# A change to a kernel

A Trainium2 kernel in Tile. Each change is traced through the code before it is run; then its result is given, and at the end why.

## The inputs

From the reference program:

~~~python
D_MODEL = 1024
BATCH = 1
SEQ = 1024
DEPTH = 1
CHUNK = 64
Q_BLOCK = 128
SB_HEAD_DIM = 64
SB_HEADS = D_MODEL // 128
SB_WIDTH = SB_HEADS * SB_HEAD_DIM
SSM_WIDTH = D_MODEL // 2
SSM_GROUP = 16
SSM_GROUPS = SSM_WIDTH // SSM_GROUP
SSM_STATE = 64
N_MEM = 256
XA_HEADS = 4
XA_HEAD_DIM = D_MODEL // XA_HEADS
D_FF = 11 * D_MODEL // 4
CONV_WIDTH = 3
RMS_EPS = 1e-6
IN_WIDTH = 3 * SB_WIDTH + SSM_WIDTH + 2 * D_MODEL
kernel_name = "hybrid_stickbreak_s5_memxattn_convffn"
_drawn_inputs = setup_inputs
def setup_inputs(seed: int = 0) -> dict:
    key = jax.random.key(seed)
    ks = jax.random.split(key, 32)
    L, D, G, P, C = DEPTH, D_MODEL, SSM_GROUPS, SSM_STATE, SSM_GROUP
    gain = lambda k: 1.0 + _normal(k, (L, D), 0.05)
    return {
        "x": _normal(ks[0], (BATCH, SEQ, D), 1.0),
        "mem": _normal(ks[1], (BATCH, N_MEM, D), 1.0),
        "norm_mix_pre": gain(ks[2]),
        "norm_mix_post": gain(ks[3]),
        "w_in": _normal(ks[4], (L, D, IN_WIDTH), D ** -0.5),
        "b_gate": _normal(ks[5], (L, 2 * D), 0.01),
        "ssm_a_re": -0.5 + _normal(ks[6], (L, G, P), 0.01),
        "ssm_a_im": jnp.pi * jnp.arange(P, dtype=jnp.float32)[None, None, :] + _normal(ks[7], (L, G, P), 0.01),
        "ssm_log_dt": jax.random.uniform(ks[8], (L, G), jnp.float32, math.log(1e-3), math.log(1e-1)),
        "ssm_b_re": _normal(ks[9], (L, G, P, C), (2 * C) ** -0.5),
        "ssm_b_im": _normal(ks[10], (L, G, P, C), (2 * C) ** -0.5),
        "ssm_c_re": _normal(ks[11], (L, G, C, P), (2 * P) ** -0.5),
        "ssm_c_im": _normal(ks[12], (L, G, C, P), (2 * P) ** -0.5),
        "ssm_d": _normal(ks[13], (L, SSM_WIDTH), 1.0),
        "ssm_w_glu": _normal(ks[14], (L, SSM_WIDTH, SSM_WIDTH), SSM_WIDTH ** -0.5),
        "ssm_b_glu": _normal(ks[15], (L, SSM_WIDTH), 0.01),
        "w_branch_attn": _normal(ks[16], (L, SB_WIDTH, D), SB_WIDTH ** -0.5),
        "w_branch_ssm": _normal(ks[17], (L, SSM_WIDTH, D), SSM_WIDTH ** -0.5),
        "w_out": _normal(ks[18], (L, D, D), D ** -0.5),
        "norm_xa_pre": gain(ks[19]),
        "norm_xa_post": gain(ks[20]),
        "norm_mem": gain(ks[21]),
        "xa_wq": _normal(ks[22], (L, D, D), D ** -0.5),
        "xa_wk": _normal(ks[23], (L, D, D), D ** -0.5),
        "xa_wv": _normal(ks[24], (L, D, D), D ** -0.5),
        "xa_wo": _normal(ks[25], (L, D, D), D ** -0.5),
        "norm_ffn_pre": gain(ks[26]),
        "norm_ffn_post": gain(ks[27]),
        "ffn_w_up": _normal(ks[28], (L, D, 2 * D_FF), D ** -0.5),
        "ffn_conv_w": _normal(ks[29], (L, CONV_WIDTH, 2 * D_FF), CONV_WIDTH ** -0.5),
        "ffn_conv_b": _normal(ks[30], (L, 2 * D_FF), 0.01),
        "ffn_w_down": _normal(ks[31], (L, D_FF, D), D_FF ** -0.5),
    }
def setup_inputs(seed=0):
    import zlib
    import numpy as np
    out = dict(_drawn_inputs(seed))
    spreads = {}
    factors = {'b_gate': 8.0,
     'ssm_a_re': 64.0,
     'ssm_b_re': 3.708,
     'ssm_b_im': 3.676,
     'ssm_c_re': 3.647,
     'ssm_c_im': 3.682,
     'ssm_b_glu': 33.472,
     'ffn_conv_b': 7.978}
    for name, (base, spread) in spreads.items():
        noise = np.random.default_rng([zlib.crc32(name.encode()), seed]).standard_normal(out[name].shape)
        drawn = base * np.exp(spread * noise) if base else spread * noise
        out[name] = __import__('jax').numpy.asarray(drawn.astype(out[name].dtype))
    for name, factor in factors.items():
        out[name] = (out[name] * factor).astype(out[name].dtype)
    return out
~~~

## The kernel

This version passes the check below. Parts that the changes do not touch are left out, as marked.

~~~python
import math
from contextlib import ExitStack, contextmanager
import concourse.bass as bass
import concourse.tile as tile
from concourse import mybir
from concourse.masks import make_identity
from concourse._compat import with_exitstack
F32 = mybir.dt.float32
F32R = mybir.dt.float32r
BF16 = mybir.dt.bfloat16
AF = mybir.ActivationFunctionType
ALU = mybir.AluOpType
AX = mybir.AxisListType
PSUM = bass.MemoryType.PSUM
DRAM = bass.MemoryType.DRAM
P = 128
S = 1024
D = 1024
KT = D // P
NF = 22
EPS = 1e-6
NEG = -1e30
WS = 2
LATE = 4
EARLY_SSM = (10, 12, 14)
EARLY_ATT = ((15, 1), (3, 5), (7, 13), (2, 4, 6))
TWO_PI = 2.0 * math.pi
PI_CLAMP = 3.1415925
MAGIC = 12582912.0
# ... lines 30 to 32 left out
def bc(ap, axis, shape):
    return ap.unsqueeze(axis).to_broadcast(shape)
@with_exitstack
def kernel_body(ctx: ExitStack, tc: tile.TileContext, a: dict, out: bass.AP, dbg=None):
    nc = tc.nc
    V, G, C, T = nc.vector, nc.gpsimd, nc.scalar, nc.tensor
    dma = nc.sync.dma_start
    const = ctx.enter_context(tc.tile_pool(name="const", bufs=1, side="left"))
    wpool = ctx.enter_context(tc.tile_pool(name="wpool", bufs=3, side="left"))
    dpool = ctx.enter_context(tc.tile_pool(name="dpool", bufs=1, space=DRAM))
    ha = ctx.enter_context(tc.tile_pool(name="ha", bufs=4, side="left"))
    v_d = dpool.tile([S, 512], F32, name="v_d")
    os_d = dpool.tile([4, P, S], F32, name="os_d")
    oa_d = dpool.tile([4, P, S], F32, name="oa_d")
    g_d = dpool.tile([16, P, S], F32, name="g_d")
    mk_d = dpool.tile([P, KT, 256], F32, name="mk_d")
    mv_d = dpool.tile([P, 2, D], F32, name="mv_d")
    x1_d = dpool.tile([KT, P, D], F32, name="x1_d")
    x2_d = dpool.tile([KT, P, D], F32, name="x2_d")
    ident = const.tile([P, P], F32, name="ident")
    make_identity(nc, ident)
    identb = const.tile([P, P], BF16, name="identb")
    V.tensor_copy(identb, ident)
    maskb = const.tile([P, P], BF16, name="maskb")
# ... lines 57 to 61 left out
    zcol = const.tile([P, 1], F32, name="zcol")
    G.memset(zcol, 0.0)
    mhalf = const.tile([P, 1], F32, name="mhalf")
    G.memset(mhalf, -0.5)
    bgate = const.tile([P, 16], F32, name="bgate")
    bglu = const.tile([P, 4], F32, name="bglu")
    psum = {}
    @contextmanager
    def banks(**tags):
        outer = dict(psum)
        with tc.tile_pool(name="ps_" + "_".join(tags), bufs=1, space=PSUM, reuse_waits="tile") as pool:
            psum.clear()
            psum.update({t: (pool, w, n) for t, (w, n) in tags.items()})
            yield
        psum.clear()
        psum.update(outer)
    def ps(tag):
        pool, w, n = psum[tag]
        return pool.tile([P, w], F32, tag=tag, name="ps_" + tag, bufs=n)
    def four(tag):
        if psum[tag][1] == 512:
            return [ps(tag) for _ in range(4)]
        t = [ps(tag), ps(tag)]
        return [t[0][:, :512], t[0][:, 512:], t[1][:, :512], t[1][:, 512:]]
    class Halves:
        def __init__(self, tag):
            self.tag, self.rest = tag, []
        def __call__(self):
            if not self.rest:
                t = ps(self.tag)
                self.rest = [t[:, 512:], t[:, :512]]
            return self.rest.pop()
    def f(ap):
        return ap.bitcast(F32)
    def wload(src, n=1024, lo=None):
        ws = wpool.tile([P, 1024], F32, tag="ws", name="ws", bufs=WS)
        wl = wpool.tile([P, 1024], F32R, tag="wl", name="wl")
        wh = wpool.tile([P, 1024], F32R, tag="wh", name="wh")
        dma(ws[:, :n], src)
        C.copy(wh[:, :n], ws[:, :n])
        (lo or V).tensor_tensor(wl[:, :n], ws[:, :n], f(wh[:, :n]), op=ALU.subtract)
        return wh, wl
    def mm3(acc, sh, sl, mh, ml, first, last):
        T.matmul(acc, sh, mh, start=first, stop=False)
        T.matmul(acc, sh, ml, start=False, stop=False)
        T.matmul(acc, sl, mh, start=False, stop=last)
    def split(dh, dl, src, lo=None):
        C.copy(dh, src)
        (lo or V).tensor_tensor(dl, src, f(dh), op=ALU.subtract)
    def projT_steps(acc, w, nk, hsl):
        wh, wl = w
        for k in range(nk):
            mh, ml = hsl(k)
            mm3(acc, wh[:, k * P:(k + 1) * P], wl[:, k * P:(k + 1) * P], mh, ml, k == 0, k == nk - 1)
            yield
    def projT(acc, w, nk, hsl):
        drain(projT_steps(acc, w, nk, hsl))
    def projN_steps(acc, chunks, stat, lo=None):
        nch = len(chunks)
        for c, src in enumerate(chunks):
            wh, wl = wload(src, lo=lo)
            for k2 in range(2):
                k = 2 * c + k2
                for i in range(len(acc)):
                    sh, sl = stat(i, k)
                    mm3(acc[i], sh, sl, wh[:, k2 * 512:(k2 + 1) * 512], wl[:, k2 * 512:(k2 + 1) * 512],
                        k == 0, k == 2 * nch - 1)
                    yield
    def projN(acc, chunks, stat, lo=None):
        for _ in projN_steps(acc, chunks, stat, lo):
            pass
        return acc
    class Fill:
        def __init__(self, steps, count, slots):
            self.steps, self.rate, self.due = steps, count / slots, 0.0
        def __call__(self, slots=1):
            self.due += self.rate * slots
            while self.due >= 1.0:
                self.due -= 1.0
                next(self.steps, None)
    def pump(steps, n=1):
        for _ in range(n):
            next(steps, None)
    def drain(steps):
        for _ in steps:
            pass
    def rstd_of(pool, ss, two=False):
        r = pool.tile([P, 1], F32, tag="rstd", name="rstd", bufs=3)
        if two:
            V.tensor_tensor(r, ss[:, 0:1], ss[:, 1:2], op=ALU.add)
            V.tensor_scalar(r, r, 1.0 / D, EPS, op0=ALU.mult, op1=ALU.add)
        else:
            V.tensor_scalar(r, ss[:, 0:1], 1.0 / D, EPS, op0=ALU.mult, op1=ALU.add)
        o = pool.tile([P, 1], F32, tag="rstd2", name="rstd2", bufs=3)
        G.tensor_tensor(o, r, mhalf, op=ALU.pow)
        return o
    def norm_rows(pool, xt, xn, gain):
        ss = pool.tile([P, 2], F32, tag="ss", name="ss", bufs=3)
        C.activation(xn, xt, AF.Square, accum_out=ss[:, 0:1])
        r = rstd_of(pool, ss)
        V.scalar_tensor_tensor(xn, xt, r, gain, op0=ALU.mult, op1=ALU.mult)
    def rows_T(tag, xn, dst):
        for kk in range(2):
            tp = ps(tag)
            for k in range(4):
                T.transpose(tp[:, k * P:(k + 1) * P], xn[:, (4 * kk + k) * P:(4 * kk + k + 1) * P], ident)
            dh, dl = dst(kk)
            split(dh, dl, tp.rearrange("p (k t) -> p k t", k=4))
    def norm_T(pool, tag, xt, xn, gain, dst):
        norm_rows(pool, xt, xn, gain)
        rows_T(tag, xn, dst)
    def gain_row(pool, name):
        g = pool.tile([P, D], F32, tag=name, name=name, bufs=1)
        dma(g, a[name].partition_broadcast(P))
        return g
    hT = [[ha.tile([P, 4, S], F32R, tag="ha", name=f"hT{j}{kk}") for kk in range(2)] for j in range(2)]
    def h_hi(k, sl):
        return hT[0][k // 4][:, k % 4, sl]
    def h_lo(k, sl):
        return hT[1][k // 4][:, k % 4, sl]
    ra = ExitStack()
    ra.enter_context(banks(m=(512, 4), f=(512, 4)))
    pa = ra.enter_context(tc.tile_pool(name="pa", bufs=1, side="right"))
    r0 = ExitStack()
    p0 = r0.enter_context(tc.tile_pool(name="p0", bufs=1, side="right", reuse_waits="tile"))
    gpre = p0.tile([P, D], F32, name="gpre")
    dma(gpre, a["g_mix_pre"].partition_broadcast(P))
    for t in range(KT):
        xt = p0.tile([P, D], F32, tag="xt", name="xt", bufs=4)
        dma(xt, a["x"][t * P:(t + 1) * P, :])
        xn = p0.tile([P, D], F32, tag="xn", name="xn", bufs=2)
        norm_T(p0, "m", xt, xn, gpre,
               lambda kk: (hT[0][kk][:, :, t * P:(t + 1) * P], hT[1][kk][:, :, t * P:(t + 1) * P]))
    r0.close()
    def v_quad(qd, lo=None):
        acc = four("f")
        yield from projN_steps(acc, [a["w_in_N"][0, c] for c in range(4)],
                               lambda i, k: (h_hi(k, slice((4 * qd + i) * P, (4 * qd + i + 1) * P)),
                                             h_lo(k, slice((4 * qd + i) * P, (4 * qd + i + 1) * P))), lo=lo)
        for i in range(4):
            vt = pa.tile([P, 512], F32, tag="vt", name="vt", bufs=1)
            C.copy(vt, acc[i])
            dma(v_d[(4 * qd + i) * P:(4 * qd + i + 1) * P, :], vt)
    drain(v_quad(0))
    def gate_early(gi, pool, tag, bufs, lo=G):
        w = wload(a["w_in_T"][8 + gi], lo=lo)
        for h in range(2):
            sl = slice(h * 512, (h + 1) * 512)
            acc = ps("f")
            yield from projT_steps(acc, w, KT, lambda k, sl=sl: (h_hi(k, sl), h_lo(k, sl)))
            gt = pool.tile([P, 512], F32, tag=tag, name="glog", bufs=bufs)
            C.activation(gt, acc, AF.Identity, bias=bgate[:, gi:gi + 1])
            dma(g_d[gi][:, sl], gt)
    U = [pa.tile([P, 8, 8, 16], F32, tag="uy", name=f"U{i}", bufs=4) for i in range(4)]
    def u_half(uh):
        acc = projN(four("mf"[uh]), [a["w_in_N"][1, c] for c in range(4)],
                    lambda i, k: (h_hi(k, slice(4 * uh + i, S, 8)), h_lo(k, slice(4 * uh + i, S, 8))))
        for i in range(4):
            for q in range(4):
                (C.copy if q % 2 else V.tensor_copy)(U[q][:, :, 4 * uh + i, :], g3(acc[i])[:, 8 * q:8 * q + 8])
    def g3(ap):
        return ap.rearrange("p (g c) -> p g c", c=16)
    rp = ExitStack()
    pq = rp.enter_context(tc.tile_pool(name="pq", bufs=1, side="right", reuse_waits="tile"))
    dma(bgate, a["b_gate"])
    dma(bglu, a["b_glu"])
    sp = pq.tile([P, 3, 32], F32, name="sp")
    dma(sp, a["ssm_p"])
    sbc = pq.tile([P, 4, 512], F32, name="sbc")
    dma(sbc, a["ssm_bc"])
    a_re, a_im, ldt = sp[:, 0, :], sp[:, 1, :], sp[:, 2, :]
    ec = pq.tile([P, 32], F32, name="ec")
    G.memset(ec, math.e)
    sg = pq.tile([P, 1], F32, name="sg")
    G.memset(sg[0:64], -1.0)
    G.memset(sg[64:128], 1.0)
    def s32(name):
        return pq.tile([P, 32], F32, name=name)
    dt, xr, xr8, mag = s32("dt"), s32("xr"), s32("xr8"), s32("mag")
    rho = pa.tile([P, 32], F32, name="rho")
    G.tensor_tensor(dt, ec, ldt, op=ALU.pow)
    V.tensor_tensor(xr, a_re, dt, op=ALU.mult)
    V.tensor_scalar(xr8, xr, 8.0, None, op0=ALU.mult)
    G.tensor_tensor(mag, ec, xr, op=ALU.pow)
    G.tensor_tensor(rho, ec, xr8, op=ALU.pow)
    ang = pq.tile([P, 8, 32], F32, name="ang")
    V.tensor_tensor(ang[:, 0, :], a_im, dt, op=ALU.mult)
    for k in range(1, 8):
        V.tensor_scalar(ang[:, k, :], ang[:, 0, :], float(2 ** (k + 2)), None, op0=ALU.mult)
    nq = pq.tile([P, 8, 32], F32, name="nq")
    V.tensor_scalar(nq, ang, 1.0 / TWO_PI, None, op0=ALU.mult)
    V.tensor_scalar(nq, nq, MAGIC, None, op0=ALU.add)
    V.tensor_scalar(nq, nq, -MAGIC, None, op0=ALU.add)
    for cst in (CW1, CW2, CW3):
        V.scalar_tensor_tensor(ang, nq, -cst, ang, op0=ALU.mult, op1=ALU.add)
    V.tensor_scalar(ang, ang, PI_CLAMP, -PI_CLAMP, op0=ALU.min, op1=ALU.max)
    sn = pa.tile([P, 8, 32], F32, name="sn")
    cs = pa.tile([P, 8, 32], F32, name="cs")
# ... lines 260 to 263 left out
    pr = pa.tile([P, 32, 9], F32, name="pr")
    pi = pa.tile([P, 32, 9], F32, name="pi")
# ... lines 266 to 269 left out
    tw = pq.tile([P, 32, 4], F32, name="tw")
    for n in (1, 2, 4):
        sh = [P, 32, n]
        lo_, hi_ = slice(1, n + 1), slice(n + 1, 2 * n + 1)
        wr, wi = pr[:, :, n:n + 1].to_broadcast(sh), pi[:, :, n:n + 1].to_broadcast(sh)
        V.tensor_tensor(pr[:, :, hi_], pr[:, :, lo_], wr, op=ALU.mult)
# ... lines 276 to 281 left out
    ni = pi[:, :, 1]
    V.tensor_scalar(nr, pr[:, :, 1], -1.0, None, op0=ALU.add)
    V.tensor_tensor(den, a_re, a_re, op=ALU.mult)
    V.tensor_tensor(t32, a_im, a_im, op=ALU.mult)
    V.tensor_tensor(den, den, t32, op=ALU.add)
    V.reciprocal(inv, den)
    V.tensor_tensor(cr, nr, a_re, op=ALU.mult)
    V.tensor_tensor(t32, ni, a_im, op=ALU.mult)
    V.tensor_tensor(cr, cr, t32, op=ALU.add)
    V.tensor_tensor(cr, cr, inv, op=ALU.mult)
    V.tensor_tensor(ci, ni, a_re, op=ALU.mult)
    V.tensor_tensor(t32, nr, a_im, op=ALU.mult)
    V.tensor_tensor(ci, ci, t32, op=ALU.subtract)
    V.tensor_tensor(ci, ci, inv, op=ALU.mult)
    gc = [P, 32, 16]
    b1, b2, c1, c2 = (g3(sbc[:, i, :]) for i in range(4))
    X = pa.tile(gc, F32, name="X")
    Xs = pa.tile(gc, F32, name="Xs")
    Y1 = pa.tile(gc, F32, name="Y1")
    Y2 = pa.tile(gc, F32, name="Y2")
    tx = pq.tile(gc, F32, tag="tmp", name="tx", bufs=2)
    tx2 = pq.tile(gc, F32, tag="tmp", name="tx2", bufs=2)
    crb, cib = bc(cr, 2, gc), bc(ci, 2, gc)
    V.tensor_scalar(tx2, b2, sg, None, op0=ALU.mult)
    V.tensor_tensor(X, b1, crb, op=ALU.mult)
    V.tensor_tensor(tx, tx2, cib, op=ALU.mult)
    V.tensor_tensor(X, X, tx, op=ALU.add)
    V.tensor_tensor(Xs, tx2, crb, op=ALU.mult)
    V.tensor_tensor(tx, b1, cib, op=ALU.mult)
    V.tensor_tensor(Xs, Xs, tx, op=ALU.subtract)
    V.tensor_scalar(Y1, c1, sg, -1.0, op0=ALU.mult, op1=ALU.mult)
    V.tensor_scalar(Y2, c2, -1.0, None, op0=ALU.mult)
    dm = pa.tile([P, 32, 16], F32, name="dm")
    dma(dm.rearrange("p g c -> p (g c)"), a["ssm_d"].partition_broadcast(P))
    V.tensor_tensor(dm, dm, bc(ident[:, 112:128], 1, gc), op=ALU.mult)
    rp.close()
# ... lines 318 to 321 left out
    pb = rs.enter_context(tc.tile_pool(name="pb", bufs=1, side="right"))
    octets = {}
    def ssm_setup(o):
        g0 = 8 * o
        cosT = pb.tile([P, 8, P], F32, tag="cosT", name="cosT", bufs=2)
        sinT = pb.tile([P, 8, P], F32, tag="sinT", name="sinT", bufs=2)
        G.memset(cosT[:, :, 0:1], 1.0)
        G.memset(sinT[:, :, 0:1], 0.0)
        tb = pb.tile([P, 8, 64], F32, tag="tb", name="tb")
        tb2 = pb.tile([P, 8, 64], F32, tag="tb2", name="tb2")
        for k in range(7):
            n = 1 << k
            sh = [P, 8, n]
            lo_, hi_ = slice(0, n), slice(n, 2 * n)
            wr = bc(cs[:, k + 1, g0:g0 + 8], 2, sh)
            wi = bc(sn[:, k + 1, g0:g0 + 8], 2, sh)
# ... lines 338 to 343 left out
        W = pb.tile([P, 8, 8, 16], F32, tag="W", name="W")
        kt_ps = ps("m")
        for q in range(2):
            gs = slice(g0 + 4 * q, g0 + 4 * q + 4)
            sh = [P, 4, 8, 16]
            Wq = W[:, 4 * q:4 * q + 4]
            tq = pb.tile(sh, F32, tag="tq", name="tq", bufs=2)
# ... lines 351 to 353 left out
            for j in range(4):
                g = 4 * q + j
                T.matmul(kt_ps[:, g * 16:(g + 1) * 16], W[:, g].rearrange("p m c -> p (m c)"),
                         Y1[:, g0 + g, :], start=True, stop=True)
        ktt = pb.tile([P, 128], F32, tag="ktt", name="ktt", bufs=2)
        V.tensor_tensor(ktt, kt_ps[:, :128], dm[:, g0:g0 + 8].rearrange("p g c -> p (g c)"), op=ALU.add)
        Tt = pb.tile([P, 8, 8, 16], F32, tag="Tt", name="Tt", bufs=2)
        G.memset(Tt.rearrange("p a b c -> p (a b c)"), 0.0)
        for tau in range(8):
            dma(Tt[0:(tau + 1) * 16, tau].rearrange("p g c -> p (g c)"), ktt[(7 - tau) * 16:P, :])
        y8 = pb.tile([P, 8, 8, 16], F32, tag="y8", name="y8")
        octets[o] = (cosT, sinT, W, Tt, y8)
    def ssm_front(o, q, fill):
        g0 = 8 * o
        cosT, sinT, W, Tt, y8 = octets[o]
        gs = slice(g0 + 4 * q, g0 + 4 * q + 4)
        sh = [P, 4, 8, 16]
        e_ps = ps("m")
# ... lines 372 to 374 left out
        E1 = pb.tile([P, 4, 2, 64], F32, tag="E1", name="E1", bufs=2)
        E2 = pb.tile([P, 4, 2, 64], F32, tag="E2", name="E2", bufs=2)
# ... lines 377 to 379 left out
        F1 = pb.tile(sh, F32, tag="F1", name="F1", bufs=2)
        F2 = pb.tile(sh, F32, tag="F2", name="F2", bufs=2)
        tq1 = pb.tile(sh, F32, tag="tq", name="tq1", bufs=2)
        tq2 = pb.tile(sh, F32, tag="tq", name="tq2", bufs=2)
        prb, pib = bc(pr[:, gs, 1:9], 3, sh), bc(pi[:, gs, 1:9], 3, sh)
        y1b, y2b = bc(Y1[:, gs], 2, sh), bc(Y2[:, gs], 2, sh)
        V.tensor_tensor(F1, prb, y1b, op=ALU.mult)
        G.tensor_tensor(tq1, pib, y2b, op=ALU.mult)
        V.tensor_tensor(F1, F1, tq1, op=ALU.add)
        V.tensor_tensor(F2, prb, y2b, op=ALU.mult)
# ... lines 390 to 395 left out
        Ug = pb.tile([P, 4, P], F32, tag="Ug", name="Ug", bufs=2)
# ... lines 397 to 399 left out
        for j in range(4):
            T.matmul(b_ps[:, j * P:(j + 1) * P], E1[:, j].rearrange("p h n -> p (h n)"), Ug[:, j],
                     start=True, stop=True)
            T.matmul(bs_ps[:, j * P:(j + 1) * P], E2[:, j].rearrange("p h n -> p (h n)"), Ug[:, j],
                     start=True, stop=True)
        s3 = [P, 4, P]
        cq, sq = cosT[:, 4 * q:4 * q + 4], sinT[:, 4 * q:4 * q + 4]
        bp = pb.tile(s3, F32, tag="bp", name="bp", bufs=2)
        bt = pb.tile(s3, F32, tag="bt", name="bt")
# ... lines 409 to 411 left out
        r = pb.tile(s3, F32, tag="r", name="r")
# ... lines 413 to 415 left out
        rc = pb.tile(s3, F32, tag="rc", name="rc", bufs=2)
        rsn = pb.tile(s3, F32, tag="rsn", name="rsn", bufs=2)
# ... lines 418 to 422 left out
    def ssm_back(o, q, fill, Ug, rc, rsn, F1, F2):
        Tt, y8 = octets[o][3:]
        y_ps = ps("m")
        for j in range(4):
            yo = y_ps[:, j * P:(j + 1) * P]
            T.matmul(yo, Ug[:, j], Tt[:, :, 4 * q + j, :], start=True, stop=False)
            T.matmul(yo, rc[:, j], F1[:, j].rearrange("p m c -> p (m c)"), start=False, stop=False)
            T.matmul(yo, rsn[:, j], F2[:, j].rearrange("p m c -> p (m c)"), start=False, stop=True)
            fill()
        C.activation(y8[:, :, 4 * q:4 * q + 4, :].rearrange("p t g c -> p g t c"),
# ... lines 433 to 435 left out
        yT.append(pa.tile([P, S], F32, tag="uy", name=f"yT{o}", bufs=4))
# ... lines 437 to 442 left out
    def ssm_fill():
        yield from v_quad(1, lo=V)
        for gi in EARLY_SSM:
            yield from gate_early(gi, pa, "vt", 1, lo=V)
    steps = ssm_fill()
    fill = Fill(steps, 32 + 16 * len(EARLY_SSM), 66)
# ... lines 449 to 455 left out
    ssm_back(*pend.pop(0))
    drain(steps)
    rs.close()
    rg = ExitStack()
    pg = rg.enter_context(tc.tile_pool(name="pg", bufs=1, side="right", reuse_waits="tile"))
    yh = [pg.tile([P, S], F32R, name=f"yh{i}") for i in range(4)]
    yl = [pg.tile([P, S], F32R, name=f"yl{i}") for i in range(4)]
    for i in range(4):
        split(yh[i], yl[i], yT[i])
    for m in range(4):
        w = wload(a["w_glu_T"][m], 512)
        og = pg.tile([P, S], F32, tag="og", name="og", bufs=2)
        for h in range(2):
            sl = slice(h * 512, (h + 1) * 512)
            acc = ps("f")
            projT(acc, w, 4, lambda k: (yh[k][:, sl], yl[k][:, sl]))
            C.activation(og[:, sl], acc, AF.Sigmoid, bias=bglu[:, m:m + 1])
            G.tensor_tensor(og[:, sl], og[:, sl], yT[m][:, sl], op=ALU.mult)
        dma(os_d[m], og)
    rg.close()
    ra.close()
    rb = ExitStack()
    rb.enter_context(banks(z=(512, 3), w=(512, 2), o=(512, 1), f=(512, 2)))
    pat = rb.enter_context(tc.tile_pool(name="pat", bufs=2, side="right", reuse_waits="tile"))
    qk, vo = {}, {}
    def qk_proj(pp):
        Q = [pat.tile([P, S], F32R, tag=f"q{i}", name=f"q{i}") for i in range(2)]
        K = [pat.tile([P, S], F32R, tag=f"k{i}", name=f"k{i}") for i in range(2)]
        kl = pat.tile([P, S], F32R, tag="kl", name="kl")
        ql = pat.tile([P, S], F32R, tag="ql", name="ql", bufs=1)
        qk[pp] = Q, K, kl
        for idx, hi, lo, scale in ((4 + pp, K, kl, 1.0), (pp, Q, ql, 0.125)):
            w = wload(a["w_in_T"][idx])
            for h in range(2):
                sl = slice(h * 512, (h + 1) * 512)
                acc = ps("f")
                yield from projT_steps(acc, w, KT, lambda k, sl=sl: (h_hi(k, sl), h_lo(k, sl)))
                for i in range(2):
                    ln, xl = slice(64 * i, 64 * i + 64), slice(64 - 64 * i, 128 - 64 * i)
                    C.mul(hi[i][ln, sl], acc[ln], scale)
                    V.scalar_tensor_tensor(lo[ln, sl], acc[ln], scale, f(hi[i][ln, sl]),
                                           op0=ALU.mult, op1=ALU.subtract)
                    dma(f(hi[i][xl, sl]), f((hi[i] if hi is K else ql)[ln, sl]))
    def att_values(pp):
        v32 = pat.tile([P, KT, P], F32, tag="v32", name="v32", bufs=1)
        dma(v32, v_d[:, pp * P:(pp + 1) * P].rearrange("(k p) c -> p k c", p=P))
        vs = []
        for hd in range(2):
            vv = pat.tile([P, KT, P], F32R, tag="vv", name="vv")
            m_, x_ = slice(64 * hd, 64 * hd + 64), slice(64 - 64 * hd, 128 - 64 * hd)
            src = v32[:, :, 64 * hd:64 * hd + 64]
            C.copy(vv[:, :, m_], src)
            G.tensor_tensor(vv[:, :, x_], src, f(vv[:, :, m_]), op=ALU.subtract)
            vs.append(vv)
        vo[pp] = (vs, pat.tile([P, S], F32, tag="oT", name="oT", bufs=2),
                  pat.tile([P, S], F32, tag="ox", name="ox", bufs=1))
    def att_weights(pp, hd, c, fill):
        Q, K, kl = qk[pp]
        lanes = slice(64 * hd, 64 * hd + 64)
        ww = []
        for qi in (2 * c, 2 * c + 1):
            nk = (qi + 1) * P
            qs = slice(qi * P, (qi + 1) * P)
            s1 = pat.tile([P, S], F32, tag="s1", name="s1", bufs=4)
            s2 = pat.tile([P, S], F32, tag="s2", name="s2", bufs=2)
            for n0 in range(0, nk, 512):
                n1 = min(nk, n0 + 512)
                diag = n1 == nk
                z = ps("z")[:, :n1 - n0]
                T.matmul(z, Q[hd][:, qs], K[hd][:, n0:n1], start=True, stop=False, skip_group_check=True)
                T.matmul(z, Q[hd][lanes, qs], kl[lanes, n0:n1], start=False, stop=not diag, skip_group_check=True)
                if diag:
                    T.matmul(z[:, n1 - n0 - P:], identb, maskb, start=False, stop=True, skip_group_check=True)
                C.activation(s2[:, n0:n1], z, AF.Sigmoid, scale=-1.0)
                C.activation(s1[:, n0:n1], z, AF.Sigmoid)
                fill()
            V.tensor_tensor_scan(s2[:, :nk][:, ::-1], s2[:, :nk][:, ::-1], zcol.to_broadcast([P, nk]), 1.0,
                                 op0=ALU.mult, op1=ALU.add)
            G.tensor_tensor(s1[:, 0:nk - 1], s1[:, 0:nk - 1], s2[:, 1:nk], op=ALU.mult)
            ww.append(s1)
        return ww
    def att_apply(pp, hd, c, ww, fill):
        vs, oT, ox = vo[pp]
        vv = vs[hd]
        lanes = slice(64 * hd, 64 * hd + 64)
        xl = slice(64 - 64 * hd, 128 - 64 * hd)
        o_ps = ps("o")
        pend_w = []
        def weigh(kp, wth, wtl):
            for kt in (2 * kp, 2 * kp + 1):
                q0 = P if kt == 2 * c + 1 else 0
                for wt in (wth, wtl):
                    T.matmul(o_ps[:, q0:256], vv[:, kt], wt[:, (kt % 2) * 256 + q0:(kt % 2) * 256 + 256],
                             start=(kt == 0 and wt is wth), stop=(kt == 2 * c + 1 and wt is wtl),
                             skip_group_check=True)
        for kp in range(c + 1):
            w_ps = ps("w")
            for kt in (2 * kp, 2 * kp + 1):
                for j in range(2):
                    if kt <= 2 * c + j:
                        T.transpose(w_ps[:, (kt % 2) * 256 + j * P:(kt % 2) * 256 + (j + 1) * P],
                                    ww[j][:, kt * P:(kt + 1) * P], ident)
            wth = pat.tile([P, 512], F32R, tag="wth", name="wth", bufs=3)
            wtl = pat.tile([P, 512], F32R, tag="wtl", name="wtl", bufs=3)
            for sl in ((slice(0, 512),) if kp < c else (slice(0, 256), slice(384, 512))):
                split(wth[:, sl], wtl[:, sl], w_ps[:, sl])
            fill()
            if kp > 0:
                weigh(kp - 1, *pend_w.pop(0))
            pend_w.append((wth, wtl))
        fill()
        weigh(c, *pend_w.pop(0))
        cs_ = slice(c * 256, (c + 1) * 256)
        C.copy(oT[lanes, cs_], o_ps[lanes, 0:256])
        V.tensor_copy(ox[xl, cs_], o_ps[xl, 0:256])
        if c == 3:
            dma(ox[lanes, :], ox[xl, :])
            G.tensor_tensor(oT[lanes, :], oT[lanes, :], ox[lanes, :], op=ALU.add)
            if hd == 1:
                dma(oa_d[pp], oT)
    def att_fill(pp):
        if pp < 3:
            yield from qk_proj(pp + 1)
        for gi in EARLY_ATT[pp]:
            yield from gate_early(gi, pat, "glog", 2)
    steps = qk_proj(0)
    pend = []
    for pp in range(4):
        drain(steps)
        steps = att_fill(pp)
        fill = Fill(steps, 32 * (pp < 3) + 16 * len(EARLY_ATT[pp]), 52)
        att_values(pp)
        for n in range(8):
            pend.append((pp, n // 4, n % 4, att_weights(pp, n // 4, n % 4, fill)))
            if len(pend) == 2:
                att_apply(*pend.pop(0), fill)
    att_apply(*pend.pop(0), fill)
    drain(steps)
    rb.close()
    rm = ExitStack()
    rm.enter_context(banks(f=(512, 6), t=(512, 2)))
    pm = rm.enter_context(tc.tile_pool(name="pm", bufs=1, side="right", reuse_waits="tile"))
    mg = [pm.tile([P, S], F32, name=f"mg{i}") for i in range(KT)]
    rc_ = ExitStack()
    pc = rc_.enter_context(tc.tile_pool(name="pc", bufs=2, side="right", reuse_waits="tile"))
    gates, branch = {}, {}
    early = EARLY_SSM + sum(EARLY_ATT, ())
    def gate(br, d):
        gi = (8 if br == 0 else 0) + d
        if gi in early:
            gates[br, d] = gt = pc.tile([P, S], F32, tag="gt", name="gt", bufs=3)
            dma(gt, g_d[gi])
            C.activation(gt, gt, AF.Sigmoid)
            return
        w = wload(a["w_in_T"][8 + gi])
        gates[br, d] = gt = pc.tile([P, S], F32, tag="gt", name="gt", bufs=3)
        for h in range(2):
            sl = slice(h * 512, (h + 1) * 512)
            acc = ps("f")
            projT(acc, w, KT, lambda k: (h_hi(k, sl), h_lo(k, sl)))
            C.activation(gt[:, sl], acc, AF.Sigmoid, bias=bgate[:, gi:gi + 1])
    def branch_in(br):
        oh, ol = [], []
        for i in range(4):
            o32 = pc.tile([P, S], F32, tag="o32", name="o32")
            dma(o32, (os_d, oa_d)[br][i])
            th = pc.tile([P, S], F32R, tag=f"oh{i}", name="oh", bufs=1)
            tl = pc.tile([P, S], F32R, tag=f"ol{i}", name="ol", bufs=1)
            split(th, tl, o32)
            oh.append(th)
            ol.append(tl)
        branch[br] = oh, ol
    def merge(br, d):
# ... lines 629 to 631 left out
        for h in range(2):
            sl = slice(h * 512, (h + 1) * 512)
            acc = ps("f")
            projT(acc, w, 4, lambda k: (oh[k][:, sl], ol[k][:, sl]))
            if br == 0:
                V.tensor_tensor(mg[d][:, sl], acc, gt[:, sl], op=ALU.mult)
            else:
                V.tensor_tensor(gt[:, sl], acc, gt[:, sl], op=ALU.mult)
                G.tensor_tensor(mg[d][:, sl], mg[d][:, sl], gt[:, sl], op=ALU.add)
    memT = pc.tile([P, 2, KT, 256], F32R, name="memT", bufs=1)
    def mem_norm():
        gme = gain_row(pc, "g_mem")
        for t in range(2):
            xt = pc.tile([P, D], F32, tag="o32", name="xm")
            dma(xt, a["mem"][t * P:(t + 1) * P, :])
            xn = pc.tile([P, D], F32, tag="o32", name="xmn")
            norm_T(pc, "t", xt, xn, gme,
                   lambda kk: (memT[:, 0, 4 * kk:4 * kk + 4, t * P:(t + 1) * P],
                               memT[:, 1, 4 * kk:4 * kk + 4, t * P:(t + 1) * P]))
    def mem_k(m):
        w = wload(a["xa_wk_T"][m])
        acc = ps("t")[:, :256]
        projT(acc, w, KT, lambda k: (memT[:, 0, k, :], memT[:, 1, k, :]))
        kt32 = pc.tile([P, 512], F32, tag="kv", name="kt32")
        C.copy(kt32[:, :256], acc)
        dma(mk_d[:, m, :], kt32[:, :256])
    def mem_v(dh):
        acc = [ps("t"), ps("t")]
        for _ in projN_steps(acc, [a["xa_wv_N"][dh, c] for c in range(4)],
                             lambda i, k: (memT[:, 0, k, i * P:(i + 1) * P], memT[:, 1, k, i * P:(i + 1) * P])):
            yield
        for i in range(2):
            v32 = pc.tile([P, 512], F32, tag="kv", name="mv32")
            C.copy(v32, acc[i])
            dma(mv_d[:, i, dh * 512:(dh + 1) * 512], v32)
    gate(0, 0)
    branch_in(0)
    mem_norm()
    gate(0, 1)
    for br in range(2):
        for d in range(KT):
# ... lines 673 to 677 left out
            if br == 0:
                mem_k(d)
            else:
                if d % 4 == 0:
                    vs = mem_v(d // 4)
                pump(vs, 4 if d % 4 < 3 else 99)
        if br == 0:
            branch_in(1)
    rc_.close()
    hb = ctx.enter_context(tc.tile_pool(name="hb", bufs=4, side="left", reuse_waits="tile"))
    mT = []
    for h in range(2):
        mh = hb.tile([P, KT, 512], F32R, tag="hb", name=f"mh{h}")
        ml = hb.tile([P, KT, 512], F32R, tag="hb", name=f"ml{h}")
# ... lines 692 to 697 left out
    class OutProj:
        def __init__(self, pool, h, oT_, wname, xres, gpost, gpre, xout, hdst):
            self.__dict__.update(locals())
            self.xn = {}
            self.ys = [pool.tile([P, D], F32, tag="y", name="y", bufs=4) for _ in range(4)]
            self.ss = [pool.tile([P, 2], F32, tag="ss2", name="ss2", bufs=8) for _ in range(4)]
        def steps(self, dh, acc, tiles=range(4), lo=G):
            tiles = list(tiles)
            yield from projN_steps(acc, [a[self.wname][dh, c] for c in range(4)],
                                   lambda i, k: (self.oT_[0][:, k, tiles[i] * P:(tiles[i] + 1) * P],
                                                 self.oT_[1][:, k, tiles[i] * P:(tiles[i] + 1) * P]), lo=lo)
            for n, i in enumerate(tiles):
                ysl = self.ys[i][:, dh * 512:(dh + 1) * 512]
                C.activation(ysl, acc[n], AF.Square, accum_out=self.ss[i][:, dh:dh + 1])
                V.tensor_tensor(ysl, acc[n], self.gpost[:, dh * 512:(dh + 1) * 512], op=ALU.mult)
        def mm(self, dh, acc, tiles=range(4)):
            drain(self.steps(dh, acc, tiles))
        tag, xr = "t", "xn"
        def rows(self, i):
            pool, y = self.pool, self.ys[i]
            t = 4 * self.h + i
            xr = pool.tile([P, D], F32, tag=self.xr, name="xr", bufs=2)
            dma(xr, self.xres(t))
            r = rstd_of(pool, self.ss[i], two=True)
            V.scalar_tensor_tensor(y, y, r, xr, op0=ALU.mult, op1=ALU.add)
            dma(self.xout(t), y)
            self.xn[i] = xr if self.xr == "xn" else pool.tile([P, D], F32, tag="xn", name="xn", bufs=2)
            norm_rows(pool, y, self.xn[i], self.gpre)
        def turn(self, i):
            rows_T(self.tag, self.xn.pop(i),
                   lambda kk: (self.hdst[0][:, 4 * kk:4 * kk + 4, i * P:(i + 1) * P],
                               self.hdst[1][:, 4 * kk:4 * kk + 4, i * P:(i + 1) * P]))
        def finish(self):
            for i in range(5):
                if i < 4:
                    self.rows(i)
                    yield
                if i > 0:
                    self.turn(i - 1)
                    yield
    r5 = ExitStack()
    p5 = r5.enter_context(tc.tile_pool(name="p5", bufs=1, side="right", reuse_waits="tile"))
    gmp = gain_row(p5, "g_mix_post")
    gxp = gain_row(p5, "g_xa_pre")
    h2 = [tuple(ha.tile([P, KT, 512], F32R, tag="ha", name=f"h2{n}{h}") for n in "hl") for h in range(2)]
    def mix_out(h):
        return OutProj(p5, h, mT[h], "w_out_N", lambda t: a["x"][t * P:(t + 1) * P, :], gmp, gxp,
                       lambda t: x1_d[t], h2[h])
# ... lines 746 to 750 left out
    mk = hb.tile([P, 2, KT, 256], F32R, tag="hb", name="mk")
    mv = hb.tile([P, 2, 2, D], F32R, tag="hb", name="mv")
    def mem_load():
        for dst, src in ((mk, mk_d), (mv, mv_d)):
            d3 = dst.rearrange("p s a b -> p s (a b)")
            s2_ = src.rearrange("p a b -> p (a b)")
            for i in range(2):
                sl = slice(i * 1024, (i + 1) * 1024)
                m32 = p5.tile([P, 1024], F32, tag="m32", name="m32", bufs=1)
                dma(m32, s2_[:, sl])
                split(d3[:, 0, sl], d3[:, 1, sl], m32)
                yield
# ... lines 763 to 775 left out
    def xa_q(h, hp):
        q2[h, hp] = qt = hb.tile([P, 2, 4, 512], F32R, tag="hb", name=f"q2_{h}{hp}")
        for m in range(4):
            w = wload(a["xa_wq_T"][4 * hp + m], lo=G)
            acc = ps("m")
            yield from projT_steps(acc, w, KT, lambda k: (h2[h][0][:, k, :], h2[h][1][:, k, :]))
            split(qt[:, 0, m], qt[:, 1, m], acc)
# ... lines 783 to 794 left out
    p6 = r6.enter_context(tc.tile_pool(name="p6", bufs=1, side="right", reuse_waits="tile"))
# ... lines 796 to 798 left out
    def xa_score(h, hd, tp, fill):
        qt = q2[h, hd // 2]
        sc = ps("a").rearrange("p (t m) -> p t m", t=2)
        for t in range(2):
            ts_ = slice((2 * tp + t) * P, (2 * tp + t + 1) * P)
            for k in range(2):
                m = 2 * (hd % 2) + k
                mm3(sc[:, t], qt[:, 0, m, ts_], qt[:, 1, m, ts_], mk[:, 0, 2 * hd + k, :], mk[:, 1, 2 * hd + k, :],
                    k == 0, k == 1)
        fill(2)
        mx = p6.tile([P, 2], F32, tag="mx", name="mx", bufs=2)
        V.reduce_max(mx, sc, axis=AX.X)
        V.tensor_scalar(mx, mx, -1.0 / 16, None, op0=ALU.mult)
        pt = p6.tile(s3, F32, tag="pt", name="pt", bufs=3)
        sm = p6.tile([P, 2], F32, tag="sm", name="sm", bufs=2)
        for t in range(2):
            C.activation(pt[:, t], sc[:, t], AF.Exp, bias=mx[:, t:t + 1], scale=1.0 / 16, accum_out=sm[:, t:t + 1])
        V.reciprocal(sm, sm)
        V.tensor_tensor(pt, pt, bc(sm, 2, s3), op=ALU.mult)
        return pt
    def xa_weigh(h, hd, tp, pt, fill):
        if h not in o2:
            o2[h] = tuple(ha.tile([P, KT, 512], F32R, tag="ha", name=f"o2{n}{h}") for n in "hl")
# ... lines 822 to 825 left out
        ph = p6.tile(s3, F32R, tag="ph", name="ph", bufs=2)
        pl = p6.tile(s3, F32R, tag="pl", name="pl", bufs=2)
# ... lines 828 to 830 left out
        for k in range(2):
            m = slice((2 * hd + k) * P, (2 * hd + k + 1) * P)
            for i in range(2):
                mm3(av[:, k * 256:(k + 1) * 256], mv[:, 0, i, m], mv[:, 1, i, m], ph[:, i], pl[:, i], i == 0, i == 1)
        qs = slice(tp * 256, (tp + 1) * 256)
        split(o2[h][0][:, 2 * hd:2 * hd + 2, qs], o2[h][1][:, 2 * hd:2 * hd + 2, qs],
              av.rearrange("p (m t) -> p m t", m=2))
    ahead = {0: (0, 1), 4: (1, 0), 8: (1, 1)}
    pend = []
    steps = iter(())
    for n, (h, hd, tp) in enumerate((h, hd, tp) for h in range(2) for hd in range(4) for tp in range(2)):
        if n % 4 == 0:
            drain(steps)
            steps = xa_q(*ahead[n]) if n in ahead else iter(())
            fill = Fill(steps, 32, 16)
        pend.append((h, hd, tp, xa_score(h, hd, tp, fill)))
        if len(pend) == 3:
            xa_weigh(*pend.pop(0), fill)
    for u in pend:
        xa_weigh(*u, fill)
    def xa_out(h, o, hdst):
        return OutProj(p6, h, o, "xa_wo_N", lambda t: x1_d[t], gap, gfp, lambda t: x2_d[t], hdst)
    h3 = [tuple(hb.tile([P, KT, 512], F32R, tag="hb", name=f"h3{n}0") for n in "hl")]
# ... lines 854 to 856 left out
    h3.append(tuple(hb.tile([P, KT, 512], F32R, tag="hb", name=f"h3{n}1") for n in "hl"))
# ... lines 858 to 864 left out
    drain(fin)
    drain(a1.steps(1, [ps("m"), ps("m")], (0, 1), lo=V))
    st = a1.steps(1, [ps("a"), ps("a")], (2, 3), lo=V)
    a1.rows(0)
    pump(st, 4)
# ... lines 870 to 877 left out
    def up_steps(n, halves=(0, 1)):
        if n not in ups:
            ups[n] = (wload(a["ffn_up_T"][n], lo=G), ps("b"))
        w, up = ups[n]
        for h in halves:
            yield from projT_steps(up[:, h * 512:(h + 1) * 512], w, KT, lambda k: (h3[h][0][:, k, :], h3[h][1][:, k, :]))
    def up_mm(n):
        drain(up_steps(n))
# ... lines 886 to 900 left out
    p7 = r7.enter_context(tc.tile_pool(name="p7", bufs=2, side="right", reuse_waits="tile"))
    cw = p7.tile([P, 4, 2 * NF], F32, name="cw", bufs=1)
    dma(cw, a["ffn_conv"])
    gfo = gain_row(p7, "g_ffn_post")
    acc_t = [ha.tile([P, 4, D], F32, tag="ha", name=f"acc{j}") for j in range(2)]
    def conv(n):
        up = ups.pop(n)[1]
        c = p7.tile([P, S], F32, tag="cg" if n < NF else "cv", name="c")
        C.activation(c, up, AF.Identity, bias=cw[:, 3, n:n + 1], scale=cw[:, 2, n:n + 1])
        V.scalar_tensor_tensor(c[:, 1:], up[:, :S - 1], cw[:, 1, n:n + 1], c[:, 1:], op0=ALU.mult, op1=ALU.add)
        V.scalar_tensor_tensor(c[:, 2:], up[:, :S - 2], cw[:, 0, n:n + 1], c[:, 2:], op0=ALU.mult, op1=ALU.add)
        return c
    def up_pair(n, gt, j):
        if n not in ups:
            up_mm(n)
        cg = conv(n)
        C.activation(cg, cg, AF.Gelu_apprx_tanh)
        if NF + n not in ups:
            up_mm(NF + n)
        cv = conv(NF + n)
        G.tensor_tensor(cv, cv, cg, op=ALU.mult)
        split(gt[:, 0, j, :], gt[:, 1, j, :], cv)
    def y_of(t):
        return acc_t[t // 4][:, t % 4, :]
    def down_w(ch):
        return [wload(a["ffn_down"][2 * ch + j], lo=G) for j in range(2)]
    def down(parts, t, first=False, last=False):
        y = y_of(t)
        ts_ = slice(t * P, (t + 1) * P)
        ops = [(gt[:, 0, j, ts_], gt[:, 1, j, ts_], *wd[j]) for gt, wd in parts for j in range(2)]
        if last:
            xt = p7.tile([P, D], F32, tag="x2t", name="x2t", bufs=4)
            dma(xt, x2_d[t])
            ss = p7.tile([P, 2], F32, tag="ss", name="ss", bufs=4)
            yg = p7.tile([P, D], F32, tag=("cg", "cv")[t % 2], name="yg")
        for dh in range(2):
            ds_ = slice(dh * 512, (dh + 1) * 512)
            dn = ps("a")
            for n, (gh, gl, wh, wl) in enumerate(ops):
                mm3(dn, gh, gl, wh[:, ds_], wl[:, ds_], n == 0, n == len(ops) - 1)
            if first:
                V.tensor_copy(y[:, ds_], dn)
            else:
                V.tensor_tensor(y[:, ds_], dn, y[:, ds_], op=ALU.add)
            if last:
                jk = p7.tile([P, 512], F32, tag="jk", name="jk", bufs=2)
                C.activation(jk, y[:, ds_], AF.Square, accum_out=ss[:, dh:dh + 1])
                (V if dh and t >= LATE else G).tensor_tensor(yg[:, ds_], y[:, ds_], gfo[:, ds_], op=ALU.mult)
        if last:
            if rest:
                finish(*rest.pop(0))
            rest.append((t, rstd_of(p7, ss, two=True), yg, xt))
    rest = []
    def finish(t, r, yg, xt):
        for sl in ((slice(0, D),) if t < KT - 1 else (slice(0, 512), slice(512, D))):
            V.scalar_tensor_tensor(yg[:, sl], yg[:, sl], r, xt[:, sl], op0=ALU.mult, op1=ALU.add)
            dma(out[t * P:(t + 1) * P, sl], yg[:, sl])
    prev = None
    for ch in range(NF // 2):
        gt = ha.tile([P, 2, 2, S], F32R, tag="ha", name="gt")
        up_pair(2 * ch, gt, 0)
        if prev is not None and ch < NF // 2 - 1:
            wd = down_w(ch - 1)
            for t in range(KT):
# ... lines 965 to 969 left out
    wx = hb.tile([P, 2, 2, D], F32R, tag="hb", name="wx")
    for j in range(2):
        ws = wpool.tile([P, D], F32, tag="ws", name="ws", bufs=WS)
        dma(ws, a["ffn_down"][NF - 2 + j])
        split(wx[:, 0, j], wx[:, 1, j], ws, lo=G)
    wb = (gt, [(wx[:, 0, j], wx[:, 1, j]) for j in range(2)])
    for t in range(LATE):
        down([wa], t)
    for t in range(KT):
        down([wb] if t < LATE else [wa, wb], t, last=True)
    finish(*rest.pop(0))
    r7.close()
    rps.close()
def _tile_T(w):
    k, n = w.shape
    return w.reshape(k // P, P, n // P, P).transpose(2, 1, 0, 3).reshape(n // P, P, k)
def _tile_N(w):
    k, n = w.shape
    return w.reshape(k // 256, 2, P, n // 512, 512).transpose(3, 0, 2, 1, 4).reshape(n // 512, k // 256, P, 1024)
def layout(i):
# ... lines 990 to 1001 left out
    are, aim = i["ssm_a_re"].T, i["ssm_a_im"].T
    ldt = np.broadcast_to(i["ssm_log_dt"][None, :], (P, 32))
    o["ssm_p"] = np.stack([cat([are, are], 0), cat([aim, aim], 0), ldt], 1)
    bre, bim = (i[n].transpose(1, 0, 2).reshape(64, 512) for n in ("ssm_b_re", "ssm_b_im"))
# ... lines 1006 to 1017 left out
    o["ffn_up_T"] = _tile_T(i["ffn_w_up"])
    cwb = cat([i["ffn_conv_w"], i["ffn_conv_b"][None, :]], 0)
    o["ffn_conv"] = cwb.reshape(4, 2 * NF, P).transpose(2, 0, 1)
    o["ffn_down"] = i["ffn_w_down"].reshape(NF, P, D)
    return {k: np.ascontiguousarray(v) for k, v in o.items()}
def kernel(**inputs):
# ... lines 1024 to 1026 left out
    arrays = {f"in_{k}": v for k, v in layout(inputs).items()}
    nc = bacc.Bacc("TRN2", target_bir_lowering=False, num_devices=1)
    aps = {k[3:]: nc.dram_tensor(k, v.shape, mybir.dt.from_np(v.dtype), kind="ExternalInput").ap()
           for k, v in arrays.items()}
    out = nc.dram_tensor("out_0", (S, D), F32, kind="ExternalOutput").ap()
# ... lines 1032 to 1036 left out
~~~

## The check

Each version is built for the chip and then run in the instruction-level simulator with its race detector on. The run must end, and the outputs must be finite and agree with the reference within bounds. A version can fail by a data race, a semaphore race, a deadlock, NaN or inf, wrong values, a read of memory that it has not written, or a refusal by the build. The simulator fills memory that was never written with NaN and refuses most reads of bytes that still belong to an earlier tile. Tile gives a tile its slot at its first write; tiles of one tag take their slots in the order in which the code first writes them, while other ready work may be reordered; a deadlock over slots is found when the kernel is built.

## Change 1, to the kernel above

~~~diff
--- before.py
+++ after.py
@@ -481,10 +481,10 @@
     def qk_proj(pp):
         Q = [pat.tile([P, S], F32R, tag=f"q{i}", name=f"q{i}") for i in range(2)]
         K = [pat.tile([P, S], F32R, tag=f"k{i}", name=f"k{i}") for i in range(2)]
-        kl = pat.tile([P, S], F32R, tag="kl", name="kl")
+        kl = [pat.tile([P, S], F32R, tag=f"kl{i}", name=f"kl{i}") for i in range(2)]
         ql = pat.tile([P, S], F32R, tag="ql", name="ql", bufs=1)
         qk[pp] = Q, K, kl
-        for idx, hi, lo, scale in ((4 + pp, K, kl, 1.0), (pp, Q, ql, 0.125)):
+        for idx, hi, scale in ((4 + pp, K, 1.0), (pp, Q, 0.125)):
             w = wload(a["w_in_T"][idx])
             for h in range(2):
                 sl = slice(h * 512, (h + 1) * 512)
@@ -492,10 +492,15 @@
                 yield from projT_steps(acc, w, KT, lambda k, sl=sl: (h_hi(k, sl), h_lo(k, sl)))
                 for i in range(2):
                     ln, xl = slice(64 * i, 64 * i + 64), slice(64 - 64 * i, 128 - 64 * i)
+                    lo = kl[i] if hi is K else ql
                     C.mul(hi[i][ln, sl], acc[ln], scale)
                     V.scalar_tensor_tensor(lo[ln, sl], acc[ln], scale, f(hi[i][ln, sl]),
                                            op0=ALU.mult, op1=ALU.subtract)
-                    dma(f(hi[i][xl, sl]), f((hi[i] if hi is K else ql)[ln, sl]))
+                    if hi is K:
+                        dma(f(hi[i][xl, sl]), f(hi[i][ln, sl]))
+                        dma(f(lo[xl, sl]), f(lo[ln, sl]))
+                    else:
+                        dma(f(hi[i][xl, sl]), f(lo[ln, sl]))
     def att_values(pp):
         v32 = pat.tile([P, KT, P], F32, tag="v32", name="v32", bufs=1)
         dma(v32, v_d[:, pp * P:(pp + 1) * P].rearrange("(k p) c -> p k c", p=P))
@@ -511,7 +516,6 @@
                   pat.tile([P, S], F32, tag="ox", name="ox", bufs=1))
     def att_weights(pp, hd, c, fill):
         Q, K, kl = qk[pp]
-        lanes = slice(64 * hd, 64 * hd + 64)
         ww = []
         for qi in (2 * c, 2 * c + 1):
             nk = (qi + 1) * P
@@ -523,7 +527,7 @@
                 diag = n1 == nk
                 z = ps("z")[:, :n1 - n0]
                 T.matmul(z, Q[hd][:, qs], K[hd][:, n0:n1], start=True, stop=False, skip_group_check=True)
-                T.matmul(z, Q[hd][lanes, qs], kl[lanes, n0:n1], start=False, stop=not diag, skip_group_check=True)
+                T.matmul(z, Q[hd][:, qs], kl[hd][:, n0:n1], start=False, stop=not diag, skip_group_check=True)
                 if diag:
                     T.matmul(z[:, n1 - n0 - P:], identb, maskb, start=False, stop=True, skip_group_check=True)
                 C.activation(s2[:, n0:n1], z, AF.Sigmoid, scale=-1.0)
~~~

### Trace

1. The hunks, in order.
 - `kl` was one tile of tag "kl". It becomes a list of two [128, 1024] F32R tiles, tags "kl0" and "kl1", in pool `pat` (`bufs=2`).
 - The loop tuple loses `lo`.
 - `lo = kl[i] if hi is K else ql` is chosen per i. The K pass gets a second DMA, `dma(f(lo[xl, sl]), f(lo[ln, sl]))`; the Q pass keeps its one DMA from `ql`.
 - `lanes` goes from `att_weights`.
 - The second score matmul takes all 128 partitions of `Q[hd]` and `kl[hd]` in place of 64 lanes of each. PSUM tag "z" and its shapes do not change.

2. Does anything still use a removed name? `lanes` in `att_weights` was read only by the altered matmul. `att_apply` defines its own `lanes`. `lo` is set inside the i loop before `V.scalar_tensor_tensor(lo[ln, sl], ...)`. `qk[pp] = Q, K, kl` carries the list, and `kl[hd]` with hd = 0 or 1 indexes it. `hi is K` compares list identity, and the tuple holds K itself. The names hold.

3. Are all bytes of `kl[hd]` written before the read?
 - i = 0: ln = 0:64, xl = 64:128. For h = 0, VectorE writes kl[0][0:64, 0:512] and the DMA copies that to kl[0][64:128, 0:512]. h = 1 does columns 512:1024.
 - i = 1: ln = 64:128, xl = 0:64. kl[1] is filled the same way.
 - The matmul reads `kl[hd][:, n0:n1]` with n1 at most 1024, so every byte has a writer.
 - `drain(steps)` at the head of each pp puts the whole of `qk_proj(pp)` in the code before `att_weights(pp, ...)`. Tile then tracks the read after the DMA write.
 Covered.

4. Are the values right? `Q[hd]` holds the high part of the scaled q on head lanes `ln`. On `xl` it holds the low part, copied from `ql[ln, sl]`. `K[hd]` holds k-high on both halves.
 - First matmul: qh·kh + ql·kh.
 - Second, before: qh·kl on the 64 head lanes.
 - Second, after: contraction over 128 partitions, with kl on both halves, so qh·kl + ql·kl.
 The extra term is the small low-by-low product, which belongs to the exact product. The result is at least as close to the reference.

5. Are the new operands legal? Both matmul operands now start at partition 0 with K = 128, as in the first matmul of the group. The output is still at most 512 fp32 columns in one bank. `start=False, stop=not diag` is unaltered, and the first matmul still opens the group over the same columns. The new DMA is SBUF to SBUF, F32 to F32 through `f`, on the sync queue, with no cast. Its source and destination are disjoint partition halves, so no byte is both read and written. Legal.

6. Ordering on `ql` (one buffer): for each h, VectorE writes ql[0:64] then ql[64:128], and each DMA reads it afterwards. The next `qk_proj` allocates a new "ql" tile that waits for the release of the old one, as before. Tags "kl0" and "kl1" each have two slots. `qk_proj(pp+1)` runs while pp is read, so two generations are live. The slot of pp−1 is needed again only at pp+1. The last `att_weights` of pp−1 is emitted before `att_fill(pp)` is first pumped. No slot cycle appears.

7. Does the pool still fit? The growth is one tag of 2 × 4096 bytes per partition: 8192 bytes. At this point `ra.close()` has released `pa`, and `hb`, `pm` and `pc` are opened later. Open pools are `const`, `wpool`, `ha` and `pat`. Bytes per partition:
 - const: ident 512, identb 256, maskb 256, zcol 4, mhalf 4, bgate 64, bglu 16 = 1112 (padding and lines 57 to 61 could only add).
 - wpool: ws 2 × 4096 = 8192 (`WS = 2`), wl 3 × 4096 = 12288, wh 12288; sum 32768.
 - ha: 4 × (4 × 1024 × 4) = 65536.
 Left side: 99416.

8. `pat` after the change:
 - q0, q1: 2 tags × 2 × 4096 = 16384
 - k0, k1: 16384
 - kl0, kl1: 16384
 - ql: 4096
 - v32: 8 × 128 × 4 = 4096
 - vv: 2 × 4096 = 8192
 - oT: 8192
 - ox: 4096
 - s1: 4 × 4096 = 16384
 - s2: 8192
 - wth: 3 × 2048 = 6144
 - wtl: 6144
 - glog: `gate_early(gi, pat, "glog", 2)`, 2 × 2048 = 4096
 Sum: 118784 bytes, or 116 KiB. Before the change it was 110592.

9. Total after: 99416 + 118784 = 218200 bytes, about 213.1 KiB. The Trainium skill, on its SBUF page, gives 224 KiB active per partition on trn2, less 16 KiB of DMA descriptor scratch, so about 208 KiB, or 212992 bytes, is usable. The total exceeds it by 5208 bytes. Before the change it was 210008, which fits with 2984 bytes to spare. One new 8192-byte pair is more than that slack.

10. Might the true limit be higher, as the setup lines of `kernel` are partly left out? A second phase tests the figure. With `pm` (8 × 4096 = 32768) and `pc` (gt 12288, o32 8192, oh 16384, ol 16384, memT 16384, g_mem 4096, kv 4096 = 77824), the total is 99416 + 110592 = 210008, the same as the old attention phase. Two phases ending at the same 205 KiB look like a kernel cut to fit 208 KiB. Counts such as `WS = 2`, and `bufs=1` on `ql`, `v32` and `ox`, point the same way. No printed line enlarges the space or shrinks the scratch.

11. Could slots be shared to save the space? `q{i}`, `k{i}` and `kl{i}` are separate tags, and without `offset=` only tiles of one tag share slots. `ha` cannot shrink here, since `h_hi` and `h_lo` still feed `projT_steps`. The right side holds only `pat`. The excess stays.

12. Weighing: dataflow, values, operand rules and slot order all hold. The riskiest new read, `kl[hd][:, n0:n1]`, is closed by the added `dma(f(lo[xl, sl]), f(lo[ln, sl]))`. The space is the fault: `const`, `wpool`, `ha` and `pat` need 218200 bytes per partition against about 212992. It would be met at allocation, on every schedule, before anything runs. The forecast is a refusal by the build for lack of SBUF; the remaining doubt is the unseen setup lines.

Verdict before the run: the build refuses it (chance of passing: 6 in 100).

### Result

The version was refused by the build.

~~~text
ValueError: Not enough space for pool "pat" with 116 kb per partition, max_allocated=0 in MemoryType.SB. There was 110.6875 kb per partition left
  Pool allocated at kernel.py:479
  line 1037, in kernel: kernel_body(tc, aps, out)
~~~

## Trying a fix

Steps 8 and 9 found this fault. The message's 116 kb for pool "pat" is step 8's 118784 bytes, and 110.6875 kb were left. A repair must supply 5.3125 kb; "oT" and "glog" each hold a spare buffer, together 6 kb, without touching `kl0` or `kl1`.

~~~diff
--- before.py
+++ after.py
@@ -513,5 +513,5 @@
             G.tensor_tensor(vv[:, :, x_], src, f(vv[:, :, m_]), op=ALU.subtract)
             vs.append(vv)
-        vo[pp] = (vs, pat.tile([P, S], F32, tag="oT", name="oT", bufs=2),
+        vo[pp] = (vs, pat.tile([P, S], F32, tag="oT", name="oT", bufs=1),
                   pat.tile([P, S], F32, tag="ox", name="ox", bufs=1))
     def att_weights(pp, hd, c, fill):
@@ -582,5 +582,5 @@
             yield from qk_proj(pp + 1)
         for gi in EARLY_ATT[pp]:
-            yield from gate_early(gi, pat, "glog", 2)
+            yield from gate_early(gi, pat, "glog", 1)
     steps = qk_proj(0)
     pend = []
~~~

The pool falls from 116 to 110 kb, under 110.6875. The risk is a slot cycle. The `oT` of one pp is last read by `dma(oa_d[pp], oT)`, before the next is first written in `att_apply`, and `ox` already lives in one buffer that way. Each "glog" tile is stored before the next is written. Both waits point backwards in the code, and the widened matmul reads only written bytes, so a pass is likely. Chance of passing: 91 in 100.

The patched version passed the check.

The run confirms that the pool now fits and that one slot each for "oT" and "glog" brings neither a deadlock nor a race in the simulator; the patched version was not run on a chip. The patch cures the fault and keeps the whole change. Neither edit was run alone, but 4096 or 2048 bytes by itself would not cover the shortage. It adds waits: the first `C.copy` into the next head pair's `oT` waits for the store to `oa_d`, and each gate half waits for the store of the one before.

## Why change 1 failed

The rule that decides comes from the message: a pool must fit in the space that the open pools leave, whatever the order of the instructions. Before the change `pat` took 108 KiB, and a slack of 2.6875 KiB protected these lines. The second pair of `kl` slots adds 8 KiB, more than that slack.

On a chip. The build refuses this version, so no program exists and nothing reaches a chip.

The trace in hindsight. Steps 8 and 9 decided it, and the pool sum of step 8 holds.

By the message, step 9's two margins are each off by 232 bytes: its totals leave out padding, and 208 KiB is only about the limit. So "exceeds it by 5208 bytes" should be 5440, and "2984 bytes to spare" should be 2752. Steps 10 and 12 repeat the low totals. Taking the 208 KiB of the SBUF page as the total, 232 bytes more than the 99416 of step 7 are not free for `pat`; padding zcol, mhalf and bglu to 32 bytes each makes 72 of them. Step 7 had said that padding and the left-out lines could only add.

Step 10 rested on a guess about the unseen setup lines, from two sums that it took as equal. The message now settles that doubt: the left-hand pools of step 7 plus the space left come within 232 bytes of 208 KiB. Step 10 leaves out of `pc` the small tags "ss", "rstd" and "rstd2", which `norm_T(pc, "t", xt, xn, gme, ...)` allocates there, so its two phases are close but not the same.

Step 11 looked for space in shared slots, in `ha` and in other pools on the right side. The patched version found it in buffer counts: "oT" and "glog" could each do with one slot.

To carry over. When a change adds a tag to an SBUF pool, enlarges a tag's largest tile or raises its `bufs`, add up the pool as bytes per partition times `bufs` over all its tags, and set the sum against what the other open pools leave of the 208 KiB.
